# A change to a kernel

A Trainium2 kernel in raw Bass. Each change is traced through the code before it is run; then its result is given, and at the end why.

## The inputs

From the reference program:

~~~python
D_MODEL = 1024
BATCH = 1
SEQ = 128
DEPTH = 2
DEC_BATCH = 1
DEC_SEQ = 512
PAST_LEN = 128
GRID_W = 64
D_CONV = 512
CONV_WIDTH = 31
N_HEADS = 4
HEAD_DIM = 64
V_DIM = 2 * HEAD_DIM
D_QK = N_HEADS * 2 * HEAD_DIM
D_ATTN = N_HEADS * V_DIM
D_MIX = D_CONV + D_ATTN
D_IN = 2 * D_CONV + 2 * D_QK + D_ATTN
N_EXPERTS = 16
EC_FACTOR = 2
D_EXPERT = 1024
ROPE_BASE = 10000.0
ROPE_AXIS = HEAD_DIM // 2
EPS = 1e-6
Q_BLOCK = 128
kernel_name = "hymba_conformer_diffattn_ec_dit_step"
_drawn_inputs = setup_inputs
def setup_inputs(seed: int = 0) -> dict:
    key = jax.random.key(seed)
    ks = jax.random.split(key, 32)
    def nrm(k, shape, scale):
        return jax.random.normal(k, shape, jnp.float32) * scale
    gain = lambda k, shape: 1.0 + nrm(k, shape, 0.01)
    return {
        "x_prompt": nrm(ks[0], (BATCH, SEQ, D_MODEL), 1.0),
        "x_sample": nrm(ks[1], (DEC_BATCH, DEC_SEQ, D_MODEL), 1.0),
        "c": nrm(ks[2], (DEC_BATCH, D_MODEL), 1.0),
        "cache_k": nrm(ks[3], (DEC_BATCH, DEPTH, PAST_LEN, N_HEADS, 2, HEAD_DIM), 1.0),
        "cache_v": nrm(ks[4], (DEC_BATCH, DEPTH, PAST_LEN, N_HEADS, V_DIM), 1.0),
        "c_ctx": nrm(ks[5], (D_MODEL,), 1.0),
        "norm1_g": gain(ks[6], (DEPTH, D_MODEL)),
        "w_mod": nrm(ks[7], (DEPTH, D_MODEL, 6 * D_MODEL), 0.5 * D_MODEL ** -0.5),
        "b_mod": nrm(ks[8], (DEPTH, 6 * D_MODEL), 0.02),
        "w_in": nrm(ks[9], (DEPTH, D_MODEL, D_IN), D_MODEL ** -0.5),
        "conv_w": nrm(ks[10], (DEPTH, CONV_WIDTH, D_CONV), CONV_WIDTH ** -0.5),
        "conv_b": nrm(ks[11], (DEPTH, D_CONV), 0.02),
        "conv_ln_g": gain(ks[12], (DEPTH, D_CONV)),
        "conv_ln_b": nrm(ks[13], (DEPTH, D_CONV), 0.02),
        "lambda_q1": nrm(ks[14], (DEPTH, HEAD_DIM), 0.1),
        "lambda_k1": nrm(ks[15], (DEPTH, HEAD_DIM), 0.1),
        "lambda_q2": nrm(ks[16], (DEPTH, HEAD_DIM), 0.1),
        "lambda_k2": nrm(ks[17], (DEPTH, HEAD_DIM), 0.1),
        "subln_g": gain(ks[18], (DEPTH, V_DIM)),
        "w_out": nrm(ks[19], (DEPTH, D_MIX, D_MODEL), D_MIX ** -0.5),
        "norm2_g": gain(ks[20], (DEPTH, D_MODEL)),
        "w_router": nrm(ks[21], (DEPTH, D_MODEL, N_EXPERTS), D_MODEL ** -0.5),
        "w_gate": nrm(ks[22], (DEPTH, N_EXPERTS, D_MODEL, D_EXPERT), D_MODEL ** -0.5),
        "w_up": nrm(ks[23], (DEPTH, N_EXPERTS, D_MODEL, D_EXPERT), D_MODEL ** -0.5),
        "w_down": nrm(ks[24], (DEPTH, N_EXPERTS, D_EXPERT, D_MODEL), D_EXPERT ** -0.5),
        "final_norm_g": gain(ks[25], (D_MODEL,)),
    }
def setup_inputs(seed=0):
    import zlib
    import numpy as np
    out = dict(_drawn_inputs(seed))
    spreads = {}
    factors = {'norm1_g': 5.74,
     'conv_b': 6.766,
     'conv_ln_g': 8.0,
     'conv_ln_b': 8.0,
     'lambda_k2': 2.717,
     'subln_g': 8.0,
     'norm2_g': 6.4,
     'final_norm_g': 5.554}
    for name, (base, spread) in spreads.items():
        noise = np.random.default_rng([zlib.crc32(name.encode()), seed]).standard_normal(out[name].shape)
        drawn = base * np.exp(spread * noise) if base else spread * noise
        out[name] = __import__('jax').numpy.asarray(drawn.astype(out[name].dtype))
    for name, factor in factors.items():
        out[name] = (out[name] * factor).astype(out[name].dtype)
    return out
~~~

## The kernel

This version passes the check below. Parts that the changes do not touch are left out, as marked.

~~~python
import math
from contextlib import ExitStack
import numpy as np
import concourse.bass as bass
from concourse import mybir
D = 1024
DEPTH = 2
N_CTX, N_LAT, PAST = 128, 512, 128
N_TOK = N_CTX + N_LAT
H, HD = 4, 64
VD = 2 * HD
D_CONV, TAPS = 512, 31
# ... lines 13 to 15 left out
CAP_CTX, CAP_LAT = 2 * N_CTX // EXPERTS, 2 * N_LAT // EXPERTS
CAP = CAP_LAT + CAP_CTX
EPS = 1e-6
P = 128
KD = D // P
TILES = N_TOK // P
CH = D_CONV // P
HALO = TAPS // 2
U_LEN = HALO + N_CTX + HALO + N_LAT + HALO
C_LEN = N_CTX + HALO + N_LAT
LAT0 = N_CTX + HALO
# ... lines 27 to 30 left out
MOD_ORDER = (0, 1, 2, 3, 4, 5, 10, 11, 6, 7, 8, 9)
MOD_FIRST = 4
BLK = BANK // P
# ... lines 34 to 43 left out
MOD_LIST = ([(0, m) for m in MOD_ORDER] + [(1, m) for m in MOD_ORDER[:MOD_FIRST]],
            [(1, m) for m in MOD_ORDER[MOD_FIRST:]])
MOD_EARLY = (MOD_FIRST, 0)
MOD_BLOCK = 8
MOD_GROUP = 4
MOD_COLS = 2 * MOD_GROUP
ATT = TILES * H
OUT_TILES = (1, 2, 3, 4, 0)
C_BMOD, C_N1, C_N2, C_CB, C_LG, C_LB, C_SUB, C_ALL = 0, 48, 56, 64, 68, 72, 76, 77
class Signal:
    def __init__(self, sem, per_layer, unit=1):
        self.sem, self.per_layer, self.unit = sem, per_layer, unit
    def at(self, layer, n):
        return self.sem, (n + layer * self.per_layer) * self.unit
def build(nc, x_prompt, x_sample, c, cache_k, cache_v, c_ctx, norm1_g, w_mod, b_mod, w_in, conv_w, conv_b,
          conv_ln_g, conv_ln_b, lambda_q1, lambda_k1, lambda_q2, lambda_k2, subln_g, w_out, norm2_g,
          w_router, w_gate, w_up, w_down, final_norm_g, rope_cos, rope_sin,
          y_prompt, y_sample, new_cache_k, new_cache_v):
# ... lines 62 to 66 left out
    with ctx:
        def sb(name, shape, dt=f32):
            return ctx.enter_context(nc.sbuf_tensor(name, shape, dt))
        def signal(name, per_layer=0, unit=1):
            return Signal(ctx.enter_context(nc.semaphore(name)), per_layer, unit)
        x_res = nc.dram_tensor("x_res", (N_TOK, D), f32, kind="Internal").ap()
        x_unit = nc.dram_tensor("x_unit", (N_TOK, D), f32, kind="Internal").ap()
        ring = sb("weight_ring", [P, SLOTS, UNIT])
        free_slots = ring[:, SLOTS - 2:SLOTS, :].rearrange("p s n -> p (s n)")
        mix = sb("mix", [P, KD, N_TOK])
        u_gate = sb("u_gate", [P, CH * U_LEN])
        u = u_gate[:, :].rearrange("p (c n) -> p c n", c=CH)
        gate1 = u_gate[:, 0:2 * D].rearrange("p (v n) -> p v n", v=2)
        qk = sb("qk", [P, 2, H, N_TOK])
        q_t, k_t = qk[:, 0], qk[:, 1]
        qk_flat = qk[:, :, :, :].rearrange("p a h n -> p (a h n)")
        picked = qk_flat[0:CAP, 0:D]
        added = qk_flat[0:CAP, 2 * D:3 * D]
        v_sb = sb("v_sb", [P, TILES * BANK])
        v_tok = v_sb[:, :].rearrange("p (t n) -> p t n", t=TILES)
        h2_t = v_sb[:, 0:D].rearrange("p (k n) -> p k n", k=KD)
        picked_t = v_sb[:, D:D + KD * CAP].rearrange("p (k n) -> p k n", k=KD)
        x_all = qk_flat.rearrange("p (t n) -> p t n", t=TILES)
        mix_flat = mix[:, :, :].rearrange("p k n -> p (k n)")
        hid = mix_flat[:, 0:KD * CAP].rearrange("p (k n) -> p k n", k=KD)
        silu_g = mix_flat[:, KD * CAP:2 * KD * CAP].rearrange("p (b n) -> p b n", b=2)
        result_t = mix_flat[:, 2 * KD * CAP:3 * KD * CAP].rearrange("p (k n) -> p k n", k=KD)
        x_tile = sb("x_tile", [P, 2, D])
        x_norm = sb("x_norm", [P, D])
        conv_tmp = sb("conv_tmp", [P, 2, C_LEN])
        key_rows = x_tile[:, 1, 0:BANK]
# ... lines 98 to 100 left out
        prob = free_slots[:, o:o + 4 * N_TOK].rearrange("p (b c n) -> p b c n", b=2, c=2)
        a_row = free_slots[:, o + 4 * N_TOK:o + 6 * N_TOK].rearrange("p (b n) -> p b n", b=2)
        a_col = free_slots[:, o + 6 * N_TOK:o + 7 * N_TOK]
        conv_rstd = rope_tmp[:, 0:2, :].rearrange("p b n -> p (b n)")[:, 0:C_LEN]
        gate2_cols = free_slots[:, o + 7 * N_TOK:o + 7 * N_TOK + KD * CAP].rearrange("p (k n) -> p k n", k=KD)
        assert o + 7 * N_TOK + KD * CAP <= 2 * UNIT
# ... lines 107 to 112 left out
        gate2 = sb("gate2", [CAP, D])
# ... lines 114 to 127 left out
        mod_rows = x_tile[:, 0, 0:BANK]
# ... lines 129 to 134 left out
        scale1 = sb("scale1", [P, DEPTH, KD, 2])
        scale2 = sb("scale2", [P, KD, 2])
        ssq = sb("ssq", [P, TILES + 1])
        mean_sq = sb("mean_sq", [P, TILES + 1])
        rstd = sb("rstd", [P, TILES + 1])
# ... lines 140 to 151 left out
        pick_space = qk_flat[0:EXPERTS, 4 * D:4 * D + N_TOK + 3 * CAP]
        aff_t = pick_space[:, 0:N_TOK]
        top_v = pick_space[:, N_TOK:N_TOK + CAP]
        top_f = pick_space[:, N_TOK + CAP:N_TOK + 2 * CAP]
        top_i = pick_space[:, N_TOK + 2 * CAP:N_TOK + 3 * CAP].bitcast(u32)
        row_idx = sb("row_idx", [CAP, EXPERTS], u32)
        gsel = sb("gsel", [CAP, EXPERTS])
        ps = ctx.enter_context(nc.psum_tensor("ps", [P, 8, BANK], f32))
# ... lines 160 to 175 left out
        expert_loaded = [signal(f"expert_loaded{i}", EXPERTS, 16) for i in range(6)]
        expert_used = signal("expert_used", 6 * EXPERTS)
        mod_rows_done = signal("mod_rows_done", len(MOD_LIST[0]))
        mod_rows_copied = signal("mod_rows_copied", len(MOD_LIST[0]) // MOD_GROUP)
        mod_cols_done = signal("mod_cols_done", len(MOD_LIST[0]) // MOD_GROUP)
        mod1_ready = signal("mod1_ready", 1)
# ... lines 182 to 190 stand in the diff
        h_hi_ready = signal("h_hi_ready", TILES)
        halo_zero = signal("halo_zero", 1)
        proj_done = signal("proj_done", BLOCKS)
        proj_copied = signal("proj_copied", BLOCKS)
        glu_ready = signal("glu_ready", CH)
        rope_ready = signal("rope_ready", 2)
# ... lines 197 to 255 left out
        y_ready = signal("y_ready")
        y_stored = signal("y_stored", unit=16)
# ... lines 258 to 260 left out
        def halves(bank):
            return ps[:, bank, 0:BLK * CAP].rearrange("p (f n) -> p f n", f=BLK)
        def score_rows(s):
            at = 3 * (s % 2) * BANK
            flat = ps[:, :, :].rearrange("p b n -> p (b n)")
            if s < H:
                return flat[:, at:at + 4 * BANK].rearrange("p (m n) -> p m n", m=2)[:, :, 0:N_CTX]
            return flat[:, at:at + 2 * MAP_STEP].rearrange("p (m n) -> p m n", m=2)[:, :, 0:N_TOK]
        def tokens(t):
            return slice(t * P, (t + 1) * P)
# ... lines 271 to 286 left out
        def _(sp):
            def rows8(w):
                return w.rearrange("(k p) n -> p k n", p=P)
            def proj_unit(l, i):
                sp.dma_start(ring[:, PROJ_SLOTS[l][i % 2], :].rearrange("p (k n) -> p k n", k=KD),
                             rows8(w_in[l])[:, :, PROJ_ORDER[i] * BANK:(PROJ_ORDER[i] + 1) * BANK])\
                  .then_inc(proj_loaded[i % 2].sem, 16)
            def mod_unit(l, u):
                layer, m = MOD_LIST[l][u]
                sp.dma_start(ring[:, mod_slot(l, u), :].rearrange("p (k n) -> p k n", k=KD),
                             rows8(w_mod[layer])[:, :, m * BANK:(m + 1) * BANK])\
                  .then_inc(mod_loaded[mod_slot(l, u)].sem, 16)
            def out_unit(l, half):
                sp.dma_start(ring[:, OUT_SLOTS[l][half], :].rearrange("p (k n) -> p k n", k=KD // 2),
# ... lines 301 to 304 left out
            def expert_unit(l, e, i):
                sp.dma_start(ring[:, UNIT_SLOTS[l][i], :].rearrange("p (k n) -> p k n", k=KD // 2), expert_src(l, e, i))\
                  .then_inc(expert_loaded[i].sem, 16)
            sp.dma_start(cond_rows[0:KD, :], c_ctx.rearrange("(k p) -> k p", p=P)).then_inc(cond_loaded.sem, 16)
            sp.dma_start(cond_rows[KD:2 * KD, :], c[0].rearrange("(k p) -> k p", p=P)).then_inc(cond_loaded.sem, 16)
            for l in range(DEPTH):
# ... lines 311 to 313 left out
                for i in range(2):
                    if l == 0:
                        sp.wait_ge(*mod_rows_done.at(l, i + 1))
                    else:
                        sp.wait_ge(*expert_used.at(l - 1, 6 * (EXPERTS - 1) + i + 1))
                    proj_unit(l, i)
                for u in range(first, first + 2):
                    if l == 0:
# ... lines 322 to 327 stand in the diff
                    proj_unit(l, i)
                for n in range(MOD_BLOCK, BLOCKS):
                    u = mod_at(l, n)
                    if u is not None and u + 2 < units:
                        sp.wait_ge(*mod_rows_done.at(l, u + 1))
                        mod_unit(l, u + 2)
                    if n == 3 * BLK - 1:
                        sp.wait_ge(*proj_done.at(l, n + 1))
                        proj_unit(l, 4)
                    if n == 4 * BLK - 1:
                        sp.wait_ge(*proj_done.at(l, n + 1))
                        out_unit(l, 0)
                sp.wait_ge(*proj_done.at(l, BLOCKS))
                out_unit(l, 1)
                for i in range(6):
                    if i < 2:
                        sp.wait_ge(*mod_rows_done.at(l, units - 1 + i))
                    elif i == 2:
                        sp.wait_ge(*pv_done.at(l, ATT))
                        sp.wait_ge(*gates_transposed.at(l, 2))
                        sp.wait_ge(*conv_out_ready.at(l, 1))
                    elif i == 4:
                        sp.wait_ge(*out_lo_used.at(l, 1))
                    elif i == 5:
                        sp.wait_ge(*out_done.at(l, TILES))
                    expert_unit(l, 0, i)
                with sp.Fori(1, EXPERTS) as e:
# ... lines 355 to 360 stand in the diff
            pe.wait_ge(*cond_loaded.at(0, 2))
            nc.tensor.transpose(ps[:, 0, 0:2 * KD], cond_rows, ident[0:2 * KD, 0:2 * KD])\
              .then_inc(setup_transposed.sem, 1)
            pe.wait_ge(*rows_loaded.at(0, 8))
            for l in range(DEPTH):
                nc.tensor.transpose(ps[:, 7, l * TAPS * CH:(l + 1) * TAPS * CH], conv_rows[:, l, :],
# ... lines 367 to 377 left out
            def modulation_rows(l, u):
                pe.wait_ge(mod_loaded[mod_slot(l, u)].sem, 16 * mod_loads(l, u))
                g = u % MOD_GROUP
                if g == 0 and l + u > 0:
                    pe.wait_ge(*mod_rows_copied.at(l, u // MOD_GROUP))
                w = ring[:, mod_slot(l, u), :].rearrange("p (k n) -> p k n", k=KD)
                at = MOD_COLS - 2 - 2 * g
                for k in range(KD):
                    c = k % 4
                    last = nc.tensor.matmul(ps[c * STRIP:(c + 1) * STRIP, 6, :], cond_silu[:, k, at:at + STRIP],
                                            w[:, k, :], start=(k < 4 and g == 0),
                                            stop=(k >= 4 and g == MOD_GROUP - 1))
                last.then_inc(mod_rows_done.sem, 1)
            def modulation_cols(l, group):
# ... lines 392 to 396 left out
                last.then_inc(mod_cols_done.sem, 1)
            def block_modulation(l, n):
                u = mod_at(l, n - 1)
                if u is not None and u % MOD_GROUP == MOD_GROUP - 1:
                    modulation_cols(l, u // MOD_GROUP)
# ... lines 402 to 404 left out
            def transpose_x(l, t):
                pe.wait_ge(*x_norm_ready.at(l, t + 1))
                if t >= 3:
                    pe.wait_ge(*h_lo_ready.at(l, t - 2))
                    pe.wait_ge(*h_hi_ready.at(l, t - 2))
                for k in range(KD):
                    last = nc.tensor.transpose(ps[:, 2 * (t % 3) + k // 4, tokens(k % 4)],
                                               x_all[:, t, tokens(k)], ident[:])
                last.then_inc(x_transposed.sem, 1)
            for l in range(DEPTH):
                if l == 0:
                    pe.wait_ge(*par_ready.at(0, 1))
                for u in range(MOD_EARLY[l]):
                    modulation_rows(l, u)
                    if u == 1:
                        for t in range(3):
                            transpose_x(l, t)
                if MOD_EARLY[l]:
# ... lines 423 to 437 stand in the diff
                                mix[:, k, cols], start=(k == 0), stop=(k == KD - 1))
                    last.then_inc(proj_done.sem, 1)
                    block_modulation(l, n)
                def conv_means():
                    pe.wait_ge(*conv_ready.at(l, CH))
                    if l == 0:
                        pe.wait_ge(*past_copied.at(0, 1))
                    for c0, c1, bank in ((LAT0, C_LEN, 1), (0, N_CTX, 3)):
                        for j in range(CH):
                            last = nc.tensor.matmul(ps[:, bank, 0:c1 - c0], ones[:], acc[:, j, c0:c1],
                                                    start=(j == 0), stop=(j == CH - 1))
                    last.then_inc(mean_ready.sem, 1)
                def conv_squares():
                    for j in range(CH):
# ... lines 452 to 454 left out
                        for c0, c1, bank in ((LAT0, C_LEN, 5), (0, N_CTX, 3)):
                            last = nc.tensor.matmul(ps[:, bank, 0:c1 - c0], ones[:], conv_tmp[:, j % 2, c0:c1],
# ... lines 457 to 475 left out
                pe.wait_ge(*mod_rows_copied.at(l, len(MOD_LIST[l]) // MOD_GROUP))
                for h in range(H):
                    last = nc.tensor.transpose(ps[:, 6, tokens(h)], k_t[:, h, 0:N_CTX], ident[:])
# ... lines 479 to 482 left out
                def scores(s):
# ... lines 484 to 488 left out
                    dst = score_rows(s)
                    if t == 0:
                        for m in range(2):
                            last = nc.tensor.matmul(dst[:, m, :], q[m], k[m][:, 0:N_CTX], start=True, stop=True)
                    else:
                        past = [past_k_t[m * HD:(m + 1) * HD, l, h, :] for m in range(2)]
                        nc.tensor.matmul(dst[:, 1, 0:P], q[1], k[1][:, N_CTX:2 * P], start=True, stop=True)\
                          .then_inc(shared_bank_done.sem, 1)
                        nc.tensor.matmul(dst[:, 0, 0:N_LAT], q[0], k[0][:, N_CTX:N_TOK], start=True, stop=True)
                        nc.tensor.matmul(dst[:, 1, P:N_LAT], q[1], k[1][:, 2 * P:N_TOK], start=True, stop=True)
                        nc.tensor.matmul(dst[:, 1, N_LAT:N_TOK], q[1], past[1], start=True, stop=True)
                        pe.wait_ge(*shared_bank_done.at(l, s - H + 1))
                        last = nc.tensor.matmul(dst[:, 0, N_LAT:N_TOK], q[0], past[0], start=True, stop=True)
                    last.then_inc(scores_done.sem, 1)
                def transposes(s):
# ... lines 504 to 506 left out
                    for j in range(1 if s < H else TILES):
                        if j == 4:
                            pe.wait_ge(*o_copied.at(l, s))
                        dst = ps[:, 6, tokens(j)] if j < 4 else ps[:, 7, 0:P]
                        last = nc.tensor.transpose(dst, a_row[:, s % 2, tokens(j)], ident[:])
# ... lines 512 to 681 left out
        def _(act):
            for src, at in ((b_mod, C_BMOD), (norm1_g, C_N1), (norm2_g, C_N2), (conv_b, C_CB),
# ... lines 684 to 693 left out
            def copy_mod_rows(l, group):
                act.wait_ge(*mod_rows_done.at(l, (group + 1) * MOD_GROUP))
                if l + group > 0:
                    act.wait_ge(*mod_cols_done.at(l, group))
                nc.scalar.activation(mod_rows, ps[:, 6, :], ACT.Copy).then_inc(mod_rows_copied.sem, 1)
            def block_mod_rows(l, n):
                u = mod_at(l, n)
# ... lines 701 to 706 stand in the diff
                        act.wait_ge(*mod1_ready.at(l, 1))
                    for k in range(4, KD):
                        last = nc.scalar.activation(mix[:, k, tokens(t)], ps[:, 2 * (t % 3) + 1, tokens(k - 4)],
# ... lines 710 to 724 stand in the diff
                for n, (i, b) in enumerate(BLOCK_LIST):
                    lat, con = ps[:, 2 * (n % 3), :], ps[:, 2 * (n % 3) + 1, 0:N_CTX]
                    act.wait_ge(*proj_done.at(l, n + 1))
                    if i == 0:
                        if b == 0:
                            act.wait_ge(*halo_zero.at(l, 1))
                        nc.scalar.activation(u[:, b, HALO + LAT0:HALO + LAT0 + N_LAT], lat, ACT.Copy)
                        last = nc.scalar.activation(u[:, b, HALO:HALO + N_CTX], con, ACT.Copy)
                    elif i == 1:
# ... lines 734 to 736 left out
                        last = nc.scalar.activation(conv_tmp[:, b % 2, 0:N_CTX], con, ACT.Sigmoid)
                    else:
                        dst, scale = (k_t, 1.0) if i == 2 else (q_t, HD ** -0.5)
                        nc.scalar.activation(dst[:, b, N_CTX:N_TOK], lat, ACT.Copy, scale=scale)
                        last = nc.scalar.activation(dst[:, b, 0:N_CTX], con, ACT.Copy, scale=scale)
                    last.then_inc(proj_copied.sem, 1)
                    block_mod_rows(l, n)
                def square_conv():
                    for j in range(CH):
# ... lines 746 to 748 left out
                        for c0, c1 in ((0, N_CTX), (LAT0, C_LEN)):
                            last = nc.scalar.activation(conv_tmp[:, j % 2, c0:c1], acc[:, j, c0:c1], ACT.Square)
                        last.then_inc(squared.sem, 1)
                def conv_std():
                    act.wait_ge(*square_used.at(l, CH))
                    act.wait_ge(*rope_ready.at(l, 2))
                    for c0, c1, bank in ((LAT0, C_LEN, 5), (0, N_CTX, 3)):
                        last = nc.scalar.activation(conv_rstd[:, c0:c1], ps[:, bank, 0:c1 - c0], ACT.Sqrt,
# ... lines 757 to 777 left out
                def conv_out():
                    for j in range(CH):
                        act.wait_ge(*conv_normed.at(l, j + 1))
                        for cols, src in ((slice(0, N_CTX), slice(0, N_CTX)), (slice(N_CTX, N_TOK), slice(LAT0, C_LEN))):
                            last = nc.scalar.activation(mix[:, j, cols], acc[:, j, src], ACT.Silu,
# ... lines 783 to 785 left out
                def exps(s):
                    t, b = s // H, s % 2
                    n = N_TOK if t > 0 else N_CTX
                    act.wait_ge(*neg_m_ready.at(l, s + 1))
                    for m in range(2):
                        last = nc.scalar.activation(prob[:, b, m, 0:n], score_rows(s)[:, m, :], ACT.Exp,
                                                    bias=neg_m[:, b, m:m + 1], accum_out=row_sum[:, b, m:m + 1])
# ... lines 793 to 800 left out
                for s in range(ATT):
                    n = N_TOK if s >= H else N_CTX
# ... lines 803 to 823 left out
                def unit_rows(i):
# ... lines 825 to 828 left out
                    nc.scalar.activation(x_norm[:], x_tile[:, i % 2, :], ACT.Square,
                                         accum_out=ssq[:, TILES:TILES + 1]).then_inc(ssq2_ready.sem, 1)
                    act.wait_ge(*rstd2_ready.at(l, i + 1))
                    nc.scalar.activation(x_norm[:], x_tile[:, i % 2, :], ACT.Copy, scale=rstd[:, TILES:TILES + 1])\
# ... lines 833 to 844 left out
                def router_exp(i):
                    act.wait_ge(*r_max_ready.at(l, i + 1))
                    nc.scalar.activation(r_exp[:], ps[:, 6, 0:EXPERTS], ACT.Exp, bias=r_max[:],
                                         accum_out=r_sum[:]).then_inc(r_exp_ready.sem, 1)
# ... lines 849 to 858 left out
                with act.Fori(0, EXPERTS) as e:
# ... lines 860 to 864 left out
                    for half in range(2):
                        if half == 0:
                            act.wait_ge(*result_lo_done.at(l, e + 1))
                        else:
                            act.wait_ge(*expert_used.at(l, e * 6 + 6))
                        nc.scalar.activation(result_t[:, half * BLK:(half + 1) * BLK, :], halves(4 + half), ACT.Copy)\
# ... lines 871 to 884 stand in the diff
            steps = [0]
            def step(ins):
                ins.then_inc(dve_step.sem, 1)
                steps[0] += 1
                return steps[0]
            def own(n):
                dve.wait_ge(dve_step.sem, n)
            def setup_columns():
                dve.wait_ge(*consts_ready.at(0, 2))
                nc.vector.tensor_reduce(pair_sum[:], ident[:].rearrange("p (c n) -> p n c", c=4)[:, 0:MOD_COLS, :], AX, ALU.add)
# ... lines 895 to 900 left out
            def setup_lambda():
                dve.wait_ge(*misc_loaded.at(0, 4 * DEPTH + 3 * DEPTH + 2))
                own(step(nc.vector.tensor_tensor(lam_prod, lam_rows[:, :, 0:4:2, :], lam_rows[:, :, 1:4:2, :], ALU.mult)))
                nc.vector.tensor_reduce(lam_e[:], lam_prod, AX, ALU.add).then_inc(lam_summed.sem, 1)
# ... lines 905 to 910 left out
            def setup_constants():
                dve.wait_ge(*lam_exped.at(0, 1))
                for l in range(DEPTH):
                    nc.vector.tensor_scalar(neg_lam[:, l:l + 1], lam_e[:, l, 1:2], lam_e[:, l, 0:1], -lam_init[l],
                                            ALU.subtract, ALU.add)
                    last = nc.vector.tensor_scalar(sub_cols[:, l:l + 1], par_cols[:, l, C_SUB:C_SUB + 1],
                                                   1.0 - lam_init[l], None, ALU.mult)
                last.then_inc(setup_copied.sem, 1)
            setup_columns()
            for l in range(DEPTH):
                def take_mod(at, layer, units):
                    lo, n = units[0] * BLK, len(units) * BLK
                    g, shape = at % MOD_GROUP, [P, len(units), BLK, 2]
                    col = MOD_COLS * BLK * (at // MOD_GROUP)
                    bias = par_cols[:, layer, C_BMOD + lo:C_BMOD + lo + n].rearrange("p (g b) -> p g b", b=BLK)
                    src = ps[:, 7, col:col + MOD_COLS * BLK].rearrange("p (b g v) -> p g b v", b=BLK, v=2)
                    dst = mod[:, layer, lo:lo + n, :].rearrange("p (g b) v -> p g b v", b=BLK)
                    return nc.vector.tensor_tensor(dst, src[:, g:g + len(units)], bias.unsqueeze(3).to_broadcast(shape),
                                                   ALU.add)
                def gain(dst, layer, q, at):
# ... lines 931 to 949 stand in the diff
                        last = nc.vector.tensor_scalar(mix[:, k, tokens(t)], ps[:, 2 * (t % 3), tokens(k)],
# ... lines 951 to 956 stand in the diff
                    dve.wait_ge(*proj_copied.at(l, block_no(1, b) + 1))
                    for ucol, col, n in ((HALO, 0, N_CTX), (HALO + LAT0, LAT0, N_LAT)):
                        dst = u[:, b, ucol:ucol + n]
                        last = nc.vector.tensor_tensor(dst, dst, conv_tmp[:, b % 2, col:col + n], ALU.mult)
                    last.then_inc(glu_ready.sem, 1)
                done = [0] * CH
                def taps(chunks, t0, t1):
                    for t in range(t0, t1):
                        for j in chunks:
                            w = conv_cols[:, l, t * CH + j:t * CH + j + 1]
                            src = u[:, j, t:t + C_LEN]
                            if t == 0:
                                dve.wait_ge(*glu_ready.at(l, j + 1))
                                ins = nc.vector.tensor_scalar(acc[:, j, :], src, w,
                                                              par_cols[:, l, C_CB + j:C_CB + j + 1],
                                                              ALU.mult, ALU.add)
                            else:
                                own(done[j])
                                ins = nc.vector.scalar_tensor_tensor(acc[:, j, :], src, w, acc[:, j, :],
                                                                     ALU.mult, ALU.add)
                            if t == TAPS - 1:
                                ins.then_inc(conv_ready.sem, 1)
                            else:
                                done[j] = step(ins)
                def rotate(i):
                    x = (k_t, q_t)[i][:, :, N_CTX:N_TOK]
# ... lines 983 to 985 left out
                    own(step(last))
                    nc.vector.tensor_tensor(x, x, cos_sb[:].unsqueeze(1).to_broadcast([P, H, N_LAT]), ALU.mult)
                    own(step(nc.vector.tensor_tensor(rope_tmp, rope_tmp,
                                                     sin_sb[:].unsqueeze(1).to_broadcast([P, H, N_LAT]), ALU.mult)))
                    nc.vector.tensor_tensor(x, x, rope_tmp, ALU.add).then_inc(rope_ready.sem, 1)
# ... lines 991 to 1003 left out
                for j in range(CH):
                    for c0, c1, bank in ((LAT0, C_LEN, 1), (0, N_CTX, 3)):
                        last = nc.vector.scalar_tensor_tensor(acc[:, j, c0:c1], ps[:, bank, 0:c1 - c0], -1.0 / D_CONV,
                                                              acc[:, j, c0:c1], ALU.mult, ALU.add)
# ... lines 1008 to 1011 left out
                for c0, c1 in ((0, N_CTX), (LAT0, C_LEN)):
                    last = nc.vector.reciprocal(conv_rstd[:, c0:c1], conv_rstd[:, c0:c1])
                own(step(last))
                for j in range(CH):
                    for c0, c1 in ((0, N_CTX), (LAT0, C_LEN)):
                        last = nc.vector.tensor_tensor(acc[:, j, c0:c1], acc[:, j, c0:c1], conv_rstd[:, c0:c1], ALU.mult)
                    last.then_inc(conv_normed.sem, 1)
                first, units = MOD_EARLY[l], len(MOD_LIST[l])
                dve.wait_ge(*mod_cols_done.at(l, units // MOD_GROUP))
                take_mod(first, l, MOD_ORDER[4:6])
                take_mod(first + 2, l, MOD_ORDER[6:8])
                own(step(take_mod(first + 4, l, MOD_ORDER[8:12])))
                if l + 1 < DEPTH:
                    own(step(take_mod(first + 8, l + 1, MOD_ORDER[:MOD_FIRST])))
                    gain(scale1[:, l + 1], l + 1, 1, C_N1).then_inc(mod1_ready.sem, 1)
                own(step(gain(scale2[:], l, 4, C_N2)))
                for dst, q, src in ((shift2_x, 3, mod[:, l]), (scale2_x, 0, scale2)):
                    cols = src[:, q * KD:(q + 1) * KD, :]
                    nc.vector.tensor_copy(dst[:, :, 0:CAP_LAT], cols[:, :, 1:2].to_broadcast([P, KD, CAP_LAT]))
                    last = nc.vector.tensor_copy(dst[:, :, CAP_LAT:CAP],
                                                 cols[:, :, 0:1].to_broadcast([P, KD, CAP_CTX]))
# ... lines 1033 to 1043 left out
                def o_norm(t):
                    b = t % 2
                    own(step(nc.vector.tensor_tensor(o_sq[:], o_tok[:, b], o_tok[:, b], ALU.mult)))
                    own(step(nc.vector.tensor_reduce(o_ss[:, b, :], o_sq[:], AX, ALU.add)))
                    nc.vector.tensor_scalar(o_ss[:, b, :], o_ss[:, b, :], 1.0 / VD, EPS, ALU.mult, ALU.add)\
                      .then_inc(o_mean_sq_ready.sem, 1)
                def o_scale(t):
                    b = t % 2
                    dve.wait_ge(*o_rstd_ready.at(l, t + 1))
                    nc.vector.tensor_tensor(o_tok[:, b], o_tok[:, b],
                                            o_rstd[:, b, :].unsqueeze(2).to_broadcast([P, H, VD]), ALU.mult)\
                      .then_inc(o_normed.sem, 1)
                def take_o(s):
                    dve.wait_ge(*pv_done.at(l, s + 1))
                    nc.vector.tensor_scalar(o_tok[:, (s // H) % 2, s % H, :], ps[:, 7, tokens(1)],
                                            row_r[:, s % 3, 0:1], None, ALU.mult)\
# ... lines 1060 to 1065 left out
                for s in range(ATT):
                    b = s % 2
                    n = N_TOK if s >= H else N_CTX
                    dve.wait_ge(*probs_ready.at(l, s + 1))
                    own(step(nc.vector.reciprocal(row_r[:, s % 3, :], row_sum[:, b, :])))
                    own(step(nc.vector.scalar_tensor_tensor(row_c[:, b:b + 1], row_sum[:, b, 0:1], neg_lam[:, l:l + 1],
                                                            row_r[:, s % 3, 1:2], ALU.mult, ALU.mult)))
                    nc.vector.scalar_tensor_tensor(a_row[:, b, 0:n], prob[:, b, 1, 0:n], row_c[:, b:b + 1],
                                                   prob[:, b, 0, 0:n], ALU.mult, ALU.add)\
# ... lines 1075 to 1085 left out
                out_tmp = conv_tmp[:, :, :].rearrange("p b n -> p (b n)")[:, 0:D]
                def x2(i):
# ... lines 1088 to 1092 left out
                    own(step(nc.vector.tensor_tensor(out_tmp, y, gate1[:, vec(OUT_TILES[i]), :], ALU.mult)))
                    dve.wait_ge(*x_loaded[b].at(l, i // 2 + 1))
                    nc.vector.tensor_tensor(x_tile[:, b, :], x_tile[:, b, :], out_tmp, ALU.add)\
                      .then_inc(x2_ready.sem, 1)
                def mean_square(i):
                    dve.wait_ge(*ssq2_ready.at(l, i + 1))
                    nc.vector.tensor_scalar(mean_sq[:, TILES:TILES + 1], ssq[:, TILES:TILES + 1], 1.0 / D, EPS,
                                            ALU.mult, ALU.add).then_inc(mean_sq2_ready.sem, 1)
                def h2_lo(i):
# ... lines 1102 to 1105 left out
                    for k in range(4):
                        last = nc.vector.tensor_scalar(h2_t[:, k, :], ps[:, 4, tokens(k)], scale2[:, k, v:v + 1],
                                                       mod[:, l, 3 * KD + k, v:v + 1], ALU.mult, ALU.add)
# ... lines 1109 to 1113 left out
                def affinity(i):
                    dve.wait_ge(*r_exp_ready.at(l, i + 1))
                    own(step(nc.vector.reciprocal(r_sum[:], r_sum[:])))
                    nc.vector.tensor_scalar(aff[:], r_exp[:], r_sum[:], None, ALU.mult).then_inc(aff_ready.sem, 1)
# ... lines 1118 to 1122 left out
                def top_rounds(cols, at, rounds, n):
                    left = aff_t[:, cols]
                    for r in rounds:
                        i = at + 8 * r
                        own(step(nc.vector.max(top_v[:, i:i + 8], left)))
                        found = nc.vector.max_index(top_i[:, i:i + 8], top_v[:, i:i + 8], left)
                        if r + 1 == n:
                            own(step(found))
                        else:
                            own(step(nc.vector.match_replace(left, top_v[:, i:i + 8], left, -1.0)))
                def top_latent(r0, r1):
                    top_rounds(slice(N_CTX, N_TOK), 0, range(r0, r1), CAP_LAT // 8)
# ... lines 1135 to 1161 left out
                top_rounds(slice(0, N_CTX), CAP_LAT, range(CAP_CTX // 8), CAP_CTX // 8)
                own(step(nc.vector.tensor_copy(top_f, top_i)))
                nc.vector.tensor_scalar_add(top_f[:, 0:CAP_LAT], top_f[:, 0:CAP_LAT], float(N_CTX))\
# ... lines 1165 to 1169 left out
                def modulate_picked(e):
                    dve.wait_ge(*picked_transposed.at(l, e + 1))
                    dst = picked_t.rearrange("p (a k) n -> p a k n", a=2)
# ... lines 1173 to 1175 left out
                    nc.vector.tensor_tensor(dst, src, sc, ALU.mult).then_inc(picked_scaled.sem, 1)
                    dve.wait_ge(*picked_scaled.at(l, e + 1))
                    nc.vector.tensor_tensor(dst, dst, sh, ALU.add).then_inc(picked_ready.sem, 1)
                def gated_hidden(e):
                    for half in range(2):
                        dve.wait_ge(*expert_used.at(l, e * 6 + 4))
                        dve.wait_ge(*silu_ready.at(l, e * 2 + half + 1))
                        nc.vector.tensor_tensor(hid[:, half * BLK:(half + 1) * BLK, :],
                                                silu_g[:, half, :].rearrange("p (f n) -> p f n", f=BLK),
                                                halves(2 + half), ALU.mult).then_inc(hid_ready.sem, 1)
                def gated_result(e):
                    dve.wait_ge(*result_back.at(l, e + 1))
                    dve.wait_ge(*residual_written[0].at(l, e + 3))
                    nc.vector.scalar_tensor_tensor(added, ps[0:CAP, 6:8, :].rearrange("p b n -> p (b n)"),
                                                   gsel[:, bass.ds(e, 1)], gate2[:], ALU.mult, ALU.mult)\
                      .then_inc(result_taken.sem, 1)
                modulate_picked(0)
                with dve.Fori(0, EXPERTS) as e:
                    gated_hidden(e)
# ... lines 1195 to 1206 stand in the diff
        def _(pool):
            steps = [0]
            def step(ins):
                ins.then_inc(pool_step.sem, 1)
                steps[0] += 1
                return steps[0]
            def own(n):
                pool.wait_ge(pool_step.sem, n)
            def inv_sqrt(dst, src, ready):
                nc.gpsimd.tensor_tensor(dst, src, neg_half[:, 0:src.shape[1]], ALU.pow).then_inc(ready.sem, 1)
            nc.gpsimd.memset(eps[:], EPS)
            nc.gpsimd.memset(neg_half[:], -0.5)
            own(step(nc.gpsimd.memset(ident[:], 0.0)))
# ... lines 1220 to 1223 left out
            def load_x(dst, l, t, loaded):
                src = input_rows(t) if l == 0 else x_res[tokens(t), :]
                pool.dma_start(dst, src).then_inc(loaded.sem, 16)
# ... lines 1227 to 1233 left out
                    pool.dma_start(past_v[:, l, :], cache_v[0, l].rearrange("t h d -> t (h d)"))\
                        .then_inc(misc_loaded.sem, 16)
                    pool.dma_start(router[:, l], w_router[l].rearrange("(k p) e -> p k e", p=P))\
                        .then_inc(misc_loaded.sem, 16)
                pool.dma_start(cos_sb[:], rope_cos).then_inc(misc_loaded.sem, 16)
                pool.dma_start(sin_sb[:], rope_sin).then_inc(misc_loaded.sem, 16)
# ... lines 1240 to 1247 stand in the diff
                if l == 0:
                    load_misc()
                pool.wait_ge(*mod_cols_done.at(l, len(MOD_LIST[l]) // MOD_GROUP))
                load_x(x_tile[:, 0, :], l, OUT_TILES[0], x_loaded[0])
                pool.wait_ge(*cache_stored.at(l, 2))
                load_x(x_tile[:, 1, :], l, OUT_TILES[1], x_loaded[1])
                def o_inv_sqrt(t):
                    pool.wait_ge(*o_mean_sq_ready.at(l, t + 1))
                    inv_sqrt(o_rstd[:, t % 2, :], o_ss[:, t % 2, :], o_rstd_ready)
                for t in range(TILES):
                    o_inv_sqrt(t)
                for i in range(TILES):
                    b = i % 2
                    pool.wait_ge(*x2_ready.at(l, i + 1))
                    pool.dma_start(x_res[tokens(OUT_TILES[i]), :], x_tile[:, b, :])\
                        .then_inc(residual_written[b].sem, 16)
                    pool.wait_ge(*mean_sq2_ready.at(l, i + 1))
                    inv_sqrt(rstd[:, TILES:TILES + 1], mean_sq[:, TILES:TILES + 1], rstd2_ready)
                    if i + 2 < TILES:
                        pool.wait_ge(*residual_written[b].at(l, i // 2 + 1))
                        pool.wait_ge(*unit_row_ready.at(l, i + 1))
                        load_x(x_tile[:, b, :], l, OUT_TILES[i + 2], x_loaded[b])
# ... lines 1270 to 1280 left out
                if l == DEPTH - 1:
                    pool.dma_start(h2_t.rearrange("p k n -> p (k n)"),
                                   final_norm_g.rearrange("(a n) -> a n", a=1).to_broadcast([P, D]))\
# ... lines 1284 to 1286 left out
                for e in range(EXPERTS):
                    pool.wait_ge(*residual_written[0].at(l, 3 + e))
                    pool.wait_ge(*result_taken.at(l, e + 2))
                    nc.gpsimd.indirect_dma_start(
                        out=x_res, out_offset=bass.IndirectOffsetOnAxis(ap=row_idx[:, e:e + 1], axis=0),
                        in_=added, in_offset=None, compute_op=ALU.add)\
                      .then_inc(residual_written[0].sem, 16)
                    if e + 2 <= EXPERTS:
                        gather(e + 2)
# ... lines 1296 to 1303 stand in the diff
_OUTS = [((1, N_CTX, D), 'float32'), ((1, N_LAT, D), 'float32'), ((1, DEPTH, N_CTX, H, 2, HD), 'float32'),
         ((1, DEPTH, N_CTX, H, VD), 'float32')]
def rope_constants():
    t = np.arange(N_LAT)
    inv = np.float32(ROPE_BASE) ** (-np.arange(0, ROPE_AXIS, 2, dtype=np.float32) / np.float32(ROPE_AXIS))
    p = np.arange(P)
    pos = np.where((p[:, None] % HD) < ROPE_AXIS, (t // GRID_W)[None, :], (t % GRID_W)[None, :]).astype(np.float32)
# ... lines 1311 to 1331 left out
~~~

## The check

Each version is built for the chip and then run in the instruction-level simulator with its race detector on. The run must end, and the outputs must be finite and agree with the reference within bounds. A version can fail by a data race, a semaphore race, a deadlock, NaN or inf, wrong values, a read of memory that it has not written, or a refusal by the build. The simulator fills memory that was never written with NaN and refuses most reads of bytes that still belong to an earlier tile.

## Change 1, to the kernel above

~~~diff
--- before.py
+++ after.py
@@ -182,9 +182,9 @@
         mod2_ready = signal("mod2_ready", 1)
         tile_loaded = [signal(f"tile_loaded{t}", 1, 16) for t in range(TILES)]
         x_loaded = [signal(f"x_loaded{b}", 3 - b, 16) for b in range(2)]
-        ssq_ready = signal("ssq_ready", 1)
-        mean_sq_ready = signal("mean_sq_ready", 1)
-        rstd_ready = signal("rstd_ready", 1)
+        ssq_ready = signal("ssq_ready", TILES)
+        mean_sq_ready = signal("mean_sq_ready", TILES)
+        rstd_ready = signal("rstd_ready", TILES)
         x_norm_ready = signal("x_norm_ready", TILES)
         x_transposed = signal("x_transposed", TILES)
         h_lo_ready = signal("h_lo_ready", TILES)
@@ -322,6 +322,8 @@
                         sp.wait_ge(*mod_rows_done.at(l, u - 1))
                     else:
                         sp.wait_ge(*expert_used.at(l - 1, 6 * (EXPERTS - 1) + 5 + u))
+                        for t in range(TILES):
+                            sp.wait_ge(*tile_loaded[t].at(l, 1))
                     mod_unit(l, u)
                 for i in range(2, 4):
                     sp.wait_ge(*proj_done.at(l, block_no(i - 2, BLK - 1) + 1))
@@ -355,6 +357,11 @@
                     for i in range(6):
                         sp.wait_ge(*expert_used.at(l, e * 6 + (i - 5)))
                         expert_unit(l, e, i)
+            for t in range(TILES):
+                sp.wait_ge(*y_ready.at(0, t + 1))
+                dst = y_prompt[0] if t == 0 else y_sample[0, (t - 1) * P:t * P, :]
+                sp.dma_start(dst, x_all[:, t, :]).then_inc(y_stored.sem, 16)
+            sp.wait_ge(*y_stored.at(0, TILES))
         @block.tensor
         def _(pe):
             pe.wait_ge(*consts_ready.at(0, 2))
@@ -423,15 +430,18 @@
                     modulation_cols(l, 0)
                 for t in range(3 if MOD_EARLY[l] else 0, TILES):
                     transpose_x(l, t)
-                pe.wait_ge(*h_lo_ready.at(l, TILES))
-                pe.wait_ge(*h_hi_ready.at(l, TILES))
+                pe.wait_ge(*h_lo_ready.at(l, 1))
+                pe.wait_ge(*h_hi_ready.at(l, 1))
                 for n, (i, b) in enumerate(BLOCK_LIST):
                     if b == 0:
                         pe.wait_ge(*proj_loaded[i % 2].at(l, i // 2 + 1))
                     w = ring[:, PROJ_SLOTS[l][i % 2], :].rearrange("p (k n) -> p k n", k=KD)
                     if n >= 3:
                         pe.wait_ge(*proj_copied.at(l, n - 2))
-                    for bank, cols in ((0, slice(N_CTX, N_TOK)), (1, slice(0, N_CTX))):
+                    for bank, cols in ((1, slice(0, N_CTX)), (0, slice(N_CTX, N_TOK))):
+                        if n == 0 and bank == 0:
+                            pe.wait_ge(*h_lo_ready.at(l, TILES))
+                            pe.wait_ge(*h_hi_ready.at(l, TILES))
                         for k in range(KD):
                             last = nc.tensor.matmul(
                                 ps[:, 2 * (n % 3) + bank, 0:cols.stop - cols.start], w[:, k, tokens(b)],
@@ -701,6 +711,12 @@
                 if u is not None and u % MOD_GROUP == MOD_GROUP - 1:
                     copy_mod_rows(l, u // MOD_GROUP)
             for l in range(DEPTH):
+                def square_tile(t):
+                    act.wait_ge(*tile_loaded[t].at(l, 1))
+                    if t > 0:
+                        act.wait_ge(*ssq_ready.at(l, t))
+                    nc.scalar.activation(x_tile[:, 1, :], x_all[:, t, :], ACT.Square, accum_out=ssq[:, t:t + 1])\
+                      .then_inc(ssq_ready.sem, 1)
                 def h_hi(t):
                     act.wait_ge(*x_transposed.at(l, t + 1))
                     if t == 0:
@@ -710,15 +726,19 @@
                                                     ACT.Identity, scale=scale1[:, l, k, vec(t):vec(t) + 1],
                                                     bias=mod[:, l, k, vec(t):vec(t) + 1])
                     last.then_inc(h_hi_ready.sem, 1)
-                for t in range(TILES):
-                    act.wait_ge(*tile_loaded[t].at(l, 1))
-                    last = nc.scalar.activation(mix_flat[:, t * D:(t + 1) * D], x_all[:, t, :], ACT.Square,
-                                               accum_out=ssq[:, t:t + 1])
-                last.then_inc(ssq_ready.sem, 1)
                 if MOD_EARLY[l]:
+                    for t in range(TILES):
+                        square_tile(t)
                     copy_mod_rows(l, 0)
-                for t in range(TILES):
-                    h_hi(t)
+                    for t in range(TILES):
+                        h_hi(t)
+                else:
+                    for t in range(3):
+                        square_tile(t)
+                    for t in range(TILES):
+                        h_hi(t)
+                        if t + 3 < TILES:
+                            square_tile(t + 3)
                 if l == 0:
                     act.wait_ge(*lam_summed.at(0, 1))
                     nc.scalar.activation(lam_e[:], lam_e[:], ACT.Exp).then_inc(lam_exped.sem, 1)
@@ -871,14 +891,10 @@
                           .then_inc(result_copied.sem, 1)
             for t in range(TILES):
                 act.wait_ge(*tile_loaded[t].at(DEPTH, 1))
-                last = nc.scalar.activation(mix_flat[:, t * D:(t + 1) * D], x_all[:, t, :], ACT.Square,
-                                               accum_out=ssq[:, t:t + 1])
-            last.then_inc(ssq_ready.sem, 1)
-            for t in range(TILES):
-                act.wait_ge(*y_ready.at(0, t + 1))
-                dst = y_prompt[0] if t == 0 else y_sample[0, (t - 1) * P:t * P, :]
-                act.dma_start(dst, x_all[:, t, :]).then_inc(y_stored.sem, 16)
-            act.wait_ge(*y_stored.at(0, TILES))
+                if t > 0:
+                    act.wait_ge(*ssq_ready.at(DEPTH, t))
+                nc.scalar.activation(x_tile[:, 1, :], x_all[:, t, :], ACT.Square, accum_out=ssq[:, t:t + 1])\
+                  .then_inc(ssq_ready.sem, 1)
             act.wait_ge(*cache_stored.at(DEPTH - 1, 2))
         @block.vector
         def _(dve):
@@ -931,19 +947,15 @@
                     g = par_cols[:, layer, at:at + KD].unsqueeze(2).to_broadcast([P, KD, 2])
                     return nc.vector.scalar_tensor_tensor(dst, mod[:, layer, q * KD:(q + 1) * KD, :], 1.0, g,
                                                           ALU.add, ALU.mult)
-                dve.wait_ge(*ssq_ready.at(l, 1))
-                nc.vector.tensor_scalar(mean_sq[:, 0:TILES], ssq[:, 0:TILES], 1.0 / D, EPS,
-                                        ALU.mult, ALU.add).then_inc(mean_sq_ready.sem, 1)
-                dve.wait_ge(*rstd_ready.at(l, 1))
-                for t in range(TILES):
+                def tile_mean_square(t):
+                    dve.wait_ge(*ssq_ready.at(l, t + 1))
+                    nc.vector.tensor_scalar(mean_sq[:, t:t + 1], ssq[:, t:t + 1], 1.0 / D, EPS,
+                                            ALU.mult, ALU.add).then_inc(mean_sq_ready.sem, 1)
+                def normalise(t):
+                    dve.wait_ge(*rstd_ready.at(l, t + 1))
                     nc.vector.tensor_scalar(x_all[:, t, :], x_all[:, t, :], rstd[:, t:t + 1], None, ALU.mult)\
                       .then_inc(x_norm_ready.sem, 1)
-                if l == 0:
-                    dve.wait_ge(*mod_cols_done.at(0, MOD_FIRST // MOD_GROUP))
-                    own(step(take_mod(0, 0, MOD_ORDER[:MOD_FIRST])))
-                    gain(scale1[:, 0], 0, 1, C_N1).then_inc(mod1_ready.sem, 1)
-                dve.wait_ge(*mod1_ready.at(l, 1))
-                for t in range(TILES):
+                def h_lo(t):
                     dve.wait_ge(*x_transposed.at(l, t + 1))
                     v = vec(t)
                     for k in range(4):
@@ -951,6 +963,23 @@
                                                        scale1[:, l, k, v:v + 1], mod[:, l, k, v:v + 1],
                                                        ALU.mult, ALU.add)
                     last.then_inc(h_lo_ready.sem, 1)
+                if l > 0:
+                    dve.wait_ge(*mod1_ready.at(l, 1))
+                tile_mean_square(0)
+                for t in range(TILES):
+                    if t + 1 < TILES:
+                        tile_mean_square(t + 1)
+                    normalise(t)
+                    if l > 0 and t > 0:
+                        h_lo(t - 1)
+                if l == 0:
+                    dve.wait_ge(*mod_cols_done.at(0, MOD_FIRST // MOD_GROUP))
+                    own(step(take_mod(0, 0, MOD_ORDER[:MOD_FIRST])))
+                    gain(scale1[:, 0], 0, 1, C_N1).then_inc(mod1_ready.sem, 1)
+                    dve.wait_ge(*mod1_ready.at(l, 1))
+                    for t in range(TILES - 1):
+                        h_lo(t)
+                h_lo(TILES - 1)
                 if l == 0:
                     setup_lambda()
                 def glu(b):
@@ -1195,12 +1224,16 @@
                     modulate_picked(e + 1)
                     gated_result(e)
             gain_rows = h2_t.rearrange("p k n -> p (k n)")
-            dve.wait_ge(*ssq_ready.at(DEPTH, 1))
-            nc.vector.tensor_scalar(mean_sq[:, 0:TILES], ssq[:, 0:TILES], 1.0 / D, EPS, ALU.mult, ALU.add)\
-              .then_inc(mean_sq_ready.sem, 1)
+            def last_mean_square(t):
+                dve.wait_ge(*ssq_ready.at(DEPTH, t + 1))
+                nc.vector.tensor_scalar(mean_sq[:, t:t + 1], ssq[:, t:t + 1], 1.0 / D, EPS, ALU.mult, ALU.add)\
+                  .then_inc(mean_sq_ready.sem, 1)
             dve.wait_ge(*gain_loaded.at(0, 1))
-            dve.wait_ge(*rstd_ready.at(DEPTH, 1))
+            last_mean_square(0)
             for t in range(TILES):
+                if t + 1 < TILES:
+                    last_mean_square(t + 1)
+                dve.wait_ge(*rstd_ready.at(DEPTH, t + 1))
                 nc.vector.scalar_tensor_tensor(x_all[:, t, :], x_all[:, t, :], rstd[:, t:t + 1], gain_rows,
                                                ALU.mult, ALU.mult).then_inc(y_ready.sem, 1)
         @block.gpsimd
@@ -1240,8 +1273,9 @@
             for l in range(DEPTH):
                 for t in range(TILES):
                     load_x(x_all[:, t, :], l, t, tile_loaded[t])
-                pool.wait_ge(*mean_sq_ready.at(l, 1))
-                inv_sqrt(rstd[:, 0:TILES], mean_sq[:, 0:TILES], rstd_ready)
+                for t in range(TILES):
+                    pool.wait_ge(*mean_sq_ready.at(l, t + 1))
+                    inv_sqrt(rstd[:, t:t + 1], mean_sq[:, t:t + 1], rstd_ready)
                 for at in (0, HALO + N_CTX, U_LEN - HALO):
                     last = nc.gpsimd.memset(u[:, :, at:at + HALO], 0.0)
                 last.then_inc(halo_zero.sem, 1)
@@ -1296,8 +1330,9 @@
                 pool.wait_ge(*residual_written[0].at(l, 3 + EXPERTS))
             for t in range(TILES):
                 load_x(x_all[:, t, :], DEPTH, t, tile_loaded[t])
-            pool.wait_ge(*mean_sq_ready.at(DEPTH, 1))
-            inv_sqrt(rstd[:, 0:TILES], mean_sq[:, 0:TILES], rstd_ready)
+            for t in range(TILES):
+                pool.wait_ge(*mean_sq_ready.at(DEPTH, t + 1))
+                inv_sqrt(rstd[:, t:t + 1], mean_sq[:, t:t + 1], rstd_ready)
 _INS = ['x_prompt', 'x_sample', 'c', 'cache_k', 'cache_v', 'c_ctx', 'norm1_g', 'w_mod', 'b_mod', 'w_in', 'conv_w',
         'conv_b', 'conv_ln_g', 'conv_ln_b', 'lambda_q1', 'lambda_k1', 'lambda_q2', 'lambda_k2', 'subln_g', 'w_out',
         'norm2_g', 'w_router', 'w_gate', 'w_up', 'w_down', 'final_norm_g']
~~~

### Trace

1. Hunks in order.
   - `ssq_ready`, `mean_sq_ready` and `rstd_ready` go from one count per layer to TILES = 5.
   - SP, layer 1: the first mod units also wait `tile_loaded[t].at(1, 1)`. SP gains the five output stores and the `y_stored` wait.
   - PE: before the projections it waits `h_lo_ready` and `h_hi_ready` at 1 only. The context part (bank 1) goes before the latent part (bank 0), and the full waits stand before the latent part of n = 0.
   - ACT: `square_tile` writes to `x_tile[:, 1, :]` instead of `mix_flat`, one signal per tile. Layer 1 interleaves squares with `h_hi`. The final squares are also per tile, and the stores leave ACT.
   - DVE: per-tile mean squares and normalisation; in layer 1 `h_lo(t - 1)` follows `normalise(t)`. The final part is also per tile.
   - Pool: per-tile `inv_sqrt` in both places.

2. Counts of the three widened signals. `at(l, n)` gives n + 5l. ACT raises `ssq_ready` five times in layer 0, five in layer 1, five at the end, so `ssq_ready.at(DEPTH, t + 1)` is 11 to 15 and the total is 15. DVE raises `mean_sq_ready` 15 times and Pool raises `rstd_ready` 15 times. Each signal has one incrementing engine. `mod1_ready.at(1, 1)` is 2, met by the two `gain(scale1...)` instructions, both before layer 1. The counts agree.

3. Can the per-tile chain read a column too early? `tile_mean_square(t)` waits `ssq_ready` at t + 1 and reads `ssq[:, t:t + 1]`. Pool waits `mean_sq_ready` at t + 1 and reads that column. `normalise(t)` waits `rstd_ready` at t + 1. It scales `x_all[:, t, :]` in place, and the square of the same tile read it earlier; `ssq_ready` at t + 1 comes from that square's completion, so the overwrite is ordered. At the end, `rstd_ready.at(DEPTH, t + 1)` gives the same order.

4. Do successive squares collide in `x_tile[:, 1, :]`? For t > 0, `act.wait_ge(*ssq_ready.at(l, t))` waits for the previous square. `mod_rows` is `x_tile[:, 0, 0:BANK]`, the other half. `key_rows` shares half 1, but its keys come from the projections, which need `h_hi` and `h_lo` of every tile for the latents, hence every square. The later load is behind `cache_stored`. In layer 1, square 0 waits for the load that Pool issues after `residual_written[0]` at 3 + EXPERTS. The wait for the last half-1 store is among lines left out. No fault shows in the printed lines.

5. Does the layer 1 interleaving lock up?
   - ACT: squares 0, 1, 2, `h_hi(0)`, square 3, `h_hi(1)`, square 4, `h_hi(2)` to `h_hi(4)`.
   - DVE: mean squares 0 and 1, `normalise(0)`; mean square 2, `normalise(1)`, `h_lo(0)`; mean square 3, `normalise(2)`, `h_lo(1)`; mean square 4, `normalise(3)`, `h_lo(2)`; `normalise(4)`, `h_lo(3)`, `h_lo(4)`.
   - Mean square 3 needs square 3, which is behind `h_hi(0)`. That needs transpose 0 and so `normalise(0)`, already issued. Mean square 4 needs `h_hi(1)`, transpose 1 and `normalise(1)`, also earlier.
   - PE transpose 3 needs `h_lo_ready` and `h_hi_ready` 1 plus `normalise(3)`; transpose 4 needs 2 of each.
   
   No cycle. In layer 0, DVE normalises all five tiles before it waits for `mod_cols_done`, and ACT finishes its squares before `copy_mod_rows(0, 0)`, so PE gets its first three transposes. That also runs through.

6. SP waits. `tile_loaded[t].at(1, 1)` is 32: one load in layer 0 and one in layer 1. Pool issues the latter after the last expert's scatter, and SP has already issued every expert unit of layer 0. It does not block. The final stores wait `y_ready` 1 to 5, and SP waits 80 on `y_stored`. Five DMAs of 16 make 80.

7. The PE hunk: operands. Context for n = 0 reads `mix[:, k, 0:128]`. `h_lo(0)` writes k = 0..3 of tile 0 and `h_hi(0)` writes k = 4..7. With both signals at 1 in the layer these are complete. The latent columns 128..639 need tiles 1 to 4, and the second pair of waits at TILES comes before bank 0. The reads of `mix` are ordered.

8. The PE hunk: destination. The old pair of waits at TILES also said that every transposed tile had been read out of PSUM. Which banks still hold tiles when the waits are at 1? `transpose_x` writes `ps[:, 2 * (t % 3) + k // 4, ...]`:
   - t = 0: banks 0, 1
   - t = 1: banks 2, 3
   - t = 2: banks 4, 5
   - t = 3: banks 0, 1
   - t = 4: banks 2, 3

   The first context matmul writes `ps[:, 2 * (0 % 3) + 1, 0:128]`, which is bank 1, columns 0..127.

9. Who still reads bank 1? `h_hi(3)` reads `ps[:, 2 * (t % 3) + 1, tokens(k - 4)]` with t = 3, so bank 1, columns 0..511; its k = 4 read is columns 0..127, the very columns that the matmul overwrites with `start=(k == 0)`. What orders PE after that read? The last PE waits are those of transpose 4: `h_lo_ready.at(l, 2)` and `h_hi_ready.at(l, 2)`, which cover tiles 0 and 1. The new waits ask only for 1 and add nothing. `proj_loaded` concerns the weight DMA; `proj_copied` applies only from n = 3. The wait for `h_hi_ready` at TILES stands after the context matmuls, since bank 1 comes first in the loop.

10. Could another chain imply it? `x_norm_ready` at 5 comes from DVE's `normalise(4)`. In layer 1 that is after square 4, which ACT issues before `h_hi(2)`, so it says nothing of `h_hi(3)`. In layer 0 the squares all precede every `h_hi`, so it says even less. PE program order puts transpose 3 before the matmul but orders no ACT read. The race exists in both layers. It is also a bank conflict: the Trainium skill's PSUM page says a TensorE write and a ScalarE read of one bank and quadrant at once raise an error, and that they must be guarded by bank.

11. Remaining places. From n = 1 the projections come after the latent part of n = 0 has waited for all five tiles. The squares leaving `mix_flat` put no earlier reader at risk: `h_lo` and `h_hi` still follow the tile loads.

12. Weighing. Counts, the ACT/DVE/Pool chain, the scratch and the stores close on the printed lines. The one fault is the context projection of block 0 writing bank 1 with no order against `h_hi(3)`. It is unordered on every schedule and occurs first in layer 0. Overwritten values could follow, but the race detector should report the pair first. The forecast is a data race on PSUM bank 1.

Verdict before the run: it fails with a data race (chance of passing: 4 in 100).

### Result

The version failed with a data race.

~~~text
PsumBankConflict: PSUM bank conflict (core 0): Activation READ(ps) and the earlier PE WRITE(ps) both use PSUM bank 1, partitions 0-31, and nothing orders them: the earlier instruction is PE instruction #87 and engine Activation is only synchronized with PE instructions through #73.
Prior Instruction I-365 :  PE Matmult out=[dt.float32@ps_set+512:[[4096, 128], [1, 128]]] in=[dt.float32@mix_set+3200:[[5120, 128], [1, 128]], dt.float32@weight_ring_set+2560:[[24576, 128], [1, 128]]] start_tensor_calc=False stop_tensor_calc=False tile_size=(128, 128) tile_position=(0, 0) 
Current Instruction I-3532 : ACT Activation wait:S[x_transposed]>=4 out=[dt.float32@mix_set+2944:[[5120, 128], [1, 128]]] in=[dt.float32@ps_set+512:[[4096, 128], [1, 128]], dt.float32@mod_set+9:[[192, 128], [1, 1]], dt.float32@scale1_set+9:[[32, 128], [1, 1]], 0] func=ActivationFunctionType.Identity 
~~~

## Trying a fix

Step 9 found this fault. The message's PE WRITE is the first context matmul of block 0 in bank 1; its Activation READ, waiting `x_transposed` >= 4, is `h_hi(3)`. PE must therefore wait for four counts of `h_hi_ready`.

~~~diff
--- before.py
+++ after.py
@@ -432,5 +432,5 @@
                     transpose_x(l, t)
                 pe.wait_ge(*h_lo_ready.at(l, 1))
-                pe.wait_ge(*h_hi_ready.at(l, 1))
+                pe.wait_ge(*h_hi_ready.at(l, 4))
                 for n, (i, b) in enumerate(BLOCK_LIST):
                     if b == 0:
~~~

Count 4 in a layer is `h_hi(3)`, the last reader of bank 1. `h_hi(4)` reads bank 3, while DVE reads banks 0, 2 and 4, so the context matmuls may still precede them. ACT reaches `h_hi(3)` from transposes PE has already issued, so no cycle arises, and no count changes. The remaining risk is in layer 1 and the ending, which the first fault hid, especially the uses of `x_tile` half 1 in left-out lines. Chance of passing: 85 in 100.

The patched version passed the check.

The run confirms the patch in the simulator; the patched version was not run on a chip. It cures the fault and gives up the overlap of the context matmuls with `h_hi(2)` and `h_hi(3)`, but not with `h_hi(4)`. The cause misreads the PE WRITE as "the first context matmul of block 0": `mix_set+3200` is 5 × 640, so k = 5, the sixth.

## Why change 1 failed

Accesses by two engines to one PSUM bank and quadrant must be ordered, as the message and the skill's PSUM page both require. Before the change, PE waited for `h_lo_ready` and `h_hi_ready` at `TILES` ahead of every projection, which protected these lines. A chip is exposed to `PSUM_COLLISION`, and the code alone lets `h_hi(3)` read projection sums; not run on a chip.

The trace in hindsight. Steps 8 and 9 decided it and hold: the bank table puts tile 3 in banks 0 and 1, and the last effective PE wait is 2 of each signal. Step 4 rested partly on left-out lines (the wait for the last half-1 store). The patched version keeps the interleaving, the per-tile signals, the `x_tile[:, 1, :]` scratch and the SP stores, so its pass settles in the simulator the doubt that step 4 left open, and agrees with steps 2, 3, 5 and 6. The run named no second fault.

To carry over. When a wait for all tiles is weakened because the consumer reads only one tile's result, check also which PSUM banks the consumer writes and which later tile, by the modulo, still has to be read out of them.
